# A change to a kernel

A Trainium2 kernel in raw Bass for eight cores. Each change is traced through the code before it is run; then its result is given, and at the end why.

## The inputs

From the reference program:

~~~python
D_MODEL = 1024
BATCH = 4
SEQ = 4096
DEPTH = 4
DEC_BATCH = 8
DEC_SEQ = 32
PAST_LEN = 1024
CHUNK = 64
N_MIXERS = 2
N_SGU_LAYERS = (DEPTH + 1) // 2
N_CONV_LAYERS = DEPTH // 2
SGU_CHUNK = 128
SGU_HEADS = 4
D_SGU_FFN = 6 * D_MODEL
D_SGU = D_SGU_FFN // 2
SGU_HEAD_DIM = D_SGU // SGU_HEADS
CONV_WIDTH = 31
CONV_STATE = CONV_WIDTH - 1
D_FF = -(-8 * D_MODEL // (3 * 256)) * 256
RMS_EPS = 1e-6
LN_EPS = 1e-5
kernel_name = "streaming_gmlp_conformer_conv_hybrid"
def setup_inputs(seed: int = 0) -> dict:
    key = jax.random.key(seed)
    ks = jax.random.split(key, 32)
    f32 = jnp.float32
    def nrm(k, shape, scale):
        return jax.random.normal(k, shape, f32) * scale
    def gain(k, shape):
        return 1.0 + 0.02 * jax.random.normal(k, shape, f32)
    return {
        "x_prompt": nrm(ks[0], (BATCH, SEQ, D_MODEL), 1.0),
        "x_sample": nrm(ks[1], (DEC_BATCH, DEC_SEQ, D_MODEL), 1.0),
        "state_conv": nrm(ks[2], (N_CONV_LAYERS, DEC_BATCH, CONV_STATE, D_MODEL), 0.5),
        "norm_mix_g": gain(ks[3], (DEPTH, D_MODEL)),
        "norm_ffn_g": gain(ks[4], (DEPTH, D_MODEL)),
        "norm_final_g": gain(ks[5], (D_MODEL,)),
        "sgu_w_in": nrm(ks[6], (N_SGU_LAYERS, D_MODEL, D_SGU_FFN), D_MODEL ** -0.5),
        "sgu_b_in": nrm(ks[7], (N_SGU_LAYERS, D_SGU_FFN), 0.02),
        "sgu_ln_g": gain(ks[8], (N_SGU_LAYERS, D_SGU)),
        "sgu_ln_b": nrm(ks[9], (N_SGU_LAYERS, D_SGU), 0.02),
        "sgu_w_s": nrm(ks[10], (N_SGU_LAYERS, SGU_HEADS, SGU_CHUNK, SGU_CHUNK), 0.5 * SGU_CHUNK ** -0.5),
        "sgu_b_s": gain(ks[11], (N_SGU_LAYERS, SGU_HEADS, SGU_CHUNK)),
        "sgu_w_out": nrm(ks[12], (N_SGU_LAYERS, D_SGU, D_MODEL), D_SGU ** -0.5),
        "sgu_b_out": nrm(ks[13], (N_SGU_LAYERS, D_MODEL), 0.02),
        "conv_w_pw1": nrm(ks[14], (N_CONV_LAYERS, D_MODEL, 2 * D_MODEL), D_MODEL ** -0.5),
        "conv_b_pw1": nrm(ks[15], (N_CONV_LAYERS, 2 * D_MODEL), 0.02),
        "conv_w_dw": nrm(ks[16], (N_CONV_LAYERS, CONV_WIDTH, D_MODEL), CONV_WIDTH ** -0.5),
        "conv_b_dw": nrm(ks[17], (N_CONV_LAYERS, D_MODEL), 0.02),
        "conv_ln_g": gain(ks[18], (N_CONV_LAYERS, D_MODEL)),
        "conv_ln_b": nrm(ks[19], (N_CONV_LAYERS, D_MODEL), 0.02),
        "conv_w_pw2": nrm(ks[20], (N_CONV_LAYERS, D_MODEL, D_MODEL), D_MODEL ** -0.5),
        "conv_b_pw2": nrm(ks[21], (N_CONV_LAYERS, D_MODEL), 0.02),
        "ffn_w_gate": nrm(ks[22], (DEPTH, D_MODEL, D_FF), D_MODEL ** -0.5),
        "ffn_w_up": nrm(ks[23], (DEPTH, D_MODEL, D_FF), D_MODEL ** -0.5),
        "ffn_w_down": nrm(ks[24], (DEPTH, D_FF, D_MODEL), D_FF ** -0.5),
    }
~~~

## The kernel

This version passes the check below. Parts that the changes do not touch are left out, as marked.

~~~python
import numpy as np
from contextlib import ExitStack
import concourse.bass as bass
import concourse.mybir as mybir
from concourse.bass_utils import run_bass_kernel_spmd
F32 = mybir.dt.float32
BF16 = mybir.dt.bfloat16
AF = mybir.ActivationFunctionType
ALU = mybir.AluOpType
NCORES = 8
D = 1024
KC = 8
# ... lines 13 to 35 left out
PP_COLS = _off
class Nothing:
    def then_inc(self, sem, n):
        return self
# ... lines 40 to 59 left out
    def wait_ge(self, sem, value):
        if self.raw is not None and self.seen.get(sem.name, 0) < value:
            self.seen[sem.name] = value
            self.raw.wait_ge(sem, value)
# ... lines 64 to 69 left out
    def tick(self, key):
        self.n += self.step
        self.value[key] = self.n
        return self.sem, self.step
    def at(self, key):
        return self.sem, self.value.get(key, 0)
    def last(self):
        return self.sem, self.n
def build_program():
    nc = bass.Bass("TRN2", target_bir_lowering=False)
    def din(name, shape):
        return nc.dram_tensor(name, list(shape), F32, kind="ExternalInput").ap()
    def dout(name, shape):
        return nc.dram_tensor(name, list(shape), F32, kind="ExternalOutput").ap()
# ... lines 84 to 86 left out
    pp_d = din("pp", [128, PP_COLS])
    mask_d = din("mask", [128, 128])
    same_d = din("same", [128, 128])
# ... lines 90 to 105 left out
    with ExitStack() as es:
        def sb(name, shape, dt):
            return es.enter_context(nc.sbuf_tensor(name, list(shape), dt))
        xA = sb("xA", [128, KC, 1152], F32)
        hA = sb("hA", [128, KC, 1152], BF16)
        BIG = sb("BIG", [128, 30720], BF16)
        AUX = sb("AUX", [128, 15872], BF16)
        RING = sb("RING", [128, NSLOT, SLOT], BF16)
        SQ = sb("SQ", [128, 2, KC, 384], BF16)
        FT = sb("FT", [128, 6, 384], F32)
        WSF = sb("WSF", [128, 4, 128], F32)
# ... lines 117 to 119 left out
        SAME = sb("SAME", [128, 128], BF16)
        WT = sb("WT", [128, 32 * 36], BF16)
        ONES = sb("ONES", [128, 128], BF16)
        PPS = sb("PPS", [128, PP_COLS], F32)
# ... lines 124 to 127 left out
        SC = sb("SC", [128, 4, 10], F32)
        EPS = sb("EPS", [128, 2], F32)
        FLAG = sb("FLAG", [128, 1], F32)
        ps = es.enter_context(nc.psum_tensor("ps", [128, 8, 512], F32))
        VS = SQ[:].rearrange("p a k n -> p (a k n)")[:, 0:2 * DSGU].bitcast(F32)
        VN = BIG[:, 0:10 * DSGU].rearrange("p (c n) -> p c n", n=DSGU)
        A_ = BIG[:, 0:22 * 1152].rearrange("p (c n) -> p c n", n=1152)
        GST = [BIG[:, 30720 - KC * 4 * n:30720].rearrange("p (c r n) -> p c r n", c=KC, r=4) for n in NT]
        GSTA = [BIG[:, 30720 - KC * 4 * n:30720].rearrange("p (c n) -> p c n", n=n) for n in NT]
        XT = [BIG[:, 0:KC * 4 * n].rearrange("p (c g n) -> p c g n", c=KC, g=4) for n in NT]
        CB16 = [BIG[:, 0:KC * 4 * NT[i]].rearrange("p (c n) -> p c n", c=KC)[:, :, 0:4 * NO[i]] for i in range(2)]
# ... lines 139 to 147 stand in the diff
        VT = AUX[:, 0:3 * 1024].bitcast(F32).rearrange("p (c n) -> p c n", n=512)
        GB = FT[:, 0:3, :].rearrange("p a n -> p (a n)")[:, 0:1024].rearrange("p (c n) -> p c n", n=512)
        RSB = WSF[:].rearrange("p h i -> p (h i)")
        CO = AUX[:, 0:4480].bitcast(F32).rearrange("p (b g n) -> p b g n", b=2, g=4)
        TW = AUX[:, 4480:4480 + NTW * 1152].rearrange("p (b d m) -> p b d m", b=NTW, d=9)
        CST = AUX[:, 14880:14880 + 2 * KC * 62].bitcast(F32).rearrange("p (c n) -> p c n", n=62)
        WTG = WT[:].rearrange("p (g d x q) -> p g d x q", g=32, d=9, x=1)
        SAMEB = SAME[:].rearrange("p (x c q) -> p x c q", x=1, q=4)
        def squares_of(kc):
            return SQL[:, kc] if kc < 5 else SQE[:, kc - 5]
        def pcol(name, idx):
            o = PP_LAYOUT[name] + idx
            return PPS[:, o:o + 1]
        def count(name, step=1):
            return Count(nc, es, name, step)
        c_mm = count("mm_done")
        c_sq = count("squares")
        c_ln = count("log_ms")
        c_rstd = count("rstd")
# ... lines 167 to 173 left out
        c_lna = count("ln_scalars_act")
        c_hc = count("conv_h")
        c_cst = count("constants")
# ... lines 177 to 194 left out
        c_lnd = count("ln_scalars_dve")
        c_lns = count("ln_sub")
        c_lnm = count("ln_mul")
        d_const = [count("d_const%d" % i, 16) for i in range(5)]
        d_x = {(tt, a): count("d_x%d_%d" % (tt, a), 16) for tt in range(3) for a in range(2)}
        d_y = {(tt, a): count("d_y%d_%d" % (tt, a), 16) for tt in range(3) for a in range(2)}
# ... lines 201 to 219 left out
        def bank(key):
            return group_no[key] % 8
# ... lines 222 to 263 left out
        def v_order(l, chunks):
            out = []
            first = 2 if l == 0 else 0
# ... lines 267 to 272 left out
        def next_site(site):
            kind, layer = site
# ... lines 275 to 277 left out
        def conv_cols(st, tt):
            first = ([0, 64, 160], [0, 96, 192])[st]
            return first[tt], (first + [NO[st]])[tt + 1] - first[tt]
# ... lines 281 to 286 left out
        LN_MEAN, LN_RSTD = (0, 1, 4), (2, 3, 5)
        def wait_x(e, st, site, m, tt):
            kind, layer = site
# ... lines 290 to 293 left out
            else:
                e.wait_ge(*d_x[tt, m // 4].at(st))
        def wait_bank(e, key):
            g = len(group_no)
            group_no[key] = g
            if g - 8 in freed_by:
                e.wait_ge(*freed_by[g - 8])
            return g % 8
        def free_bank(key, where):
            freed_by[group_no[key]] = where
# ... lines 304 to 310 left out
        def pe_stats(e, st, site, tiles, tt):
            c0, n = tiles[tt]
            key = ("norm", st, site, tt)
            b = wait_bank(e, key)
            for kc in range(KC):
                e.wait_ge(*c_sq.at((st, site, tt, kc)))
                mm = e.matmul(ps[:, b, 0:n], lhsT=ONES[:, :], rhs=SQ[:, tt % 2, kc, 0:n],
                              start=(kc == 0), stop=(kc == KC - 1))
            mm.then_inc(*c_mm.tick(key))
# ... lines 320 to 372 left out
        def pe_mix(e, st, l, dc, tiles, chunks):
            hd = dc // 6
            for tt, (c0, n) in enumerate(tiles):
                key = ("mix", st, l, dc, tt)
                b = wait_bank(e, key)
                for off, ci, rows, i0, w in mix_parts(st, c0, n):
                    e.wait_ge(*c_vn.at((st, l, ci)))
# ... lines 380 to 395 left out
        def pe_conv(e, st, layer, tiles_c1, tiles):
            l = layer // 2
            site = ("m", layer)
            for m2 in range(4):
                for tt, (c0, n) in enumerate(tiles_c1):
                    for j in range(2):
                        m = m2 * 2 + j
                        if m == 1 and tt == 0:
                            pe_stats(e, st, site, tiles_c1, 2)
                        for half in range(2):
# ... lines 406 to 409 left out
                            for kc in range(KC):
                                e.wait_ge(*c_h.at((st, site, tt, kc)))
                                mm = e.matmul(ps[:, b, 0:n], lhsT=w[:, kc, j * 128:(j + 1) * 128],
                                              rhs=hA[:, kc, c0:c0 + n], start=(kc == 0), stop=(kc == KC - 1))
                            mm.then_inc(*c_mm.tick(key))
            for gi in range(32):
# ... lines 416 to 420 left out
                for d in range(9):
                    mm = e.matmul(ps[:, b, 0:NO[st]], lhsT=TW[:, gi % NTW, d, :],
                                  rhs=XT[st][:, kc, g, d:d + NO[st]], start=(d == 0), stop=(d == 8))
                mm.then_inc(*c_mm.tick(key))
            ln_banks = {(tt, q): wait_bank(e, ("ln", st, l, tt, q)) for tt in range(3) for q in range(2)}
            for kc in range(KC):
                for tt in range(3):
# ... lines 428 to 441 stand in the diff
            w = ring_view(s, 0, 8, 512)
            off = (m % 4) * 128
            e.wait_ge(*c_hc.at((st, l, kc, tt)))
            mm = e.matmul(ps[:, b, 0:n], lhsT=w[:, kc, off:off + 128], rhs=hA[:, kc, c0:c0 + n],
                          start=(kc == 0), stop=(kc == KC - 1))
            if kc == KC - 1:
                mm.then_inc(*c_mm.tick(key))
        def pe_ln(e, st, l, tt, q, kc, b):
            t0, k = conv_cols(st, tt)
# ... lines 451 to 453 left out
            else:
                e.wait_ge(*c_sq.at((st, ("ln", l), kc)))
                src = squares_of(kc)[:, 0:4 * NO[st]]
            mm = e.matmul(ps[:, b, 0:4 * k].rearrange("p (q n) -> p q n", q=4), lhsT=ONES[:, :],
                          rhs=src.rearrange("p (q n) -> p q n", q=4)[:, :, t0:t0 + k],
                          start=(kc == 0), stop=(kc == KC - 1))
            if kc == KC - 1:
                mm.then_inc(*c_mm.tick(("ln", st, l, tt, q)))
        def pe_ffn(e, st, layer, tiles):
            site = ("f", layer)
            for mb in range(11):
                for tt, (c0, n) in enumerate(tiles):
                    for j in range(2):
                        if mb == 0 and tt == 0 and j == 1:
                            pe_stats(e, st, site, tiles, 2)
                        for half in range(2):
# ... lines 470 to 473 left out
                            for kc in range(KC):
                                e.wait_ge(*c_h.at((st, site, tt, kc)))
                                mm = e.matmul(ps[:, b, 0:n], lhsT=w[:, kc, j * 128:(j + 1) * 128],
                                              rhs=hA[:, kc, c0:c0 + n], start=(kc == 0), stop=(kc == KC - 1))
                            mm.then_inc(*c_mm.tick(key))
            for m, tt in DOWN_ORDER:
                if m == KC - 1 and tt > 0:
                    pe_stats(e, st, next_site(("f", layer)), tiles, tt - 1)
# ... lines 482 to 486 left out
                for kc in range(22):
                    e.wait_ge(*c_glu.at(("a", st, layer, kc, tt)))
                    mm = e.matmul(ps[:, b, 0:n], lhsT=w[:, kc, :], rhs=A_[:, kc, c0:c0 + n],
                                  start=(kc == 0), stop=(kc == 21))
                mm.then_inc(*c_mm.tick(key))
        def prog_pe(e):
            e.wait_ge(*c_cst.at("ones"))
            for st in range(NST):
                plan, t_final = tiles_of(st)
                for layer in range(DEPTH):
# ... lines 497 to 499 left out
                    else:
# ... lines 501 to 506 stand in the diff
                e.wait_ge(*c_mm.at(("norm", st, site, 0)))
            if (st, site, tt) == (1, ("m", 0), 0):
                e.wait_ge(*c_mm.at(("norm", 0, ("z", DEPTH), 2)))
            wait_x(e, st, site, kc, tt)
            e.activation(out=SQ[:, tt % 2, kc, 0:n], in_=xA[:, kc, c0:c0 + n],
                         func=AF.Square).then_inc(*c_sq.tick((st, site, tt, kc)))
        def act_rstd(e, st, site, tiles, tt):
            c0, n = tiles[tt]
            key = ("norm", st, site, tt)
            e.wait_ge(*c_mm.at(key))
            if tt == 2:
                e.wait_ge(*c_rstd.at((st, site, 0)))
                e.wait_ge(*c_h.at((st, site, 0, KC - 1)))
            if (st, site, tt) == (1, ("m", 0), 0):
                e.wait_ge(*c_h.at((0, ("z", DEPTH), 2, KC - 1)))
            e.activation(out=FT[:, tt % 2, 0:n], in_=ps[:, bank(key), 0:n], func=AF.Ln, scale=1.0 / D,
                         bias=EPS[:, 0:1]).then_inc(*c_ln.tick((st, site, tt)))
            free_bank(key, c_ln.at((st, site, tt)))
            e.wait_ge(*c_ln.at((st, site, tt)))
            e.activation(out=FT[:, 2 + tt % 2, 0:n], in_=FT[:, tt % 2, 0:n], func=AF.Exp,
                         scale=-0.5).then_inc(*c_rstd.tick((st, site, tt)))
        def act_norm_by_tile(e, st, site, tiles, first=0, end=3):
            for tt in range(first, end):
                for kc in range(KC):
                    if tt > 0 and kc == 3:
                        act_rstd(e, st, site, tiles, tt - 1)
                    act_square(e, st, site, tiles, tt, kc)
            if end == 3:
                act_rstd(e, st, site, tiles, 2)
# ... lines 536 to 544 stand in the diff
                key = ("v", st, l, nb, ci)
                if ci < 9:
                    dst = VN[0:rows, ci, nb * 512:(nb + 1) * 512]
                else:
                    dst = VS[0:32, nb * 512:(nb + 1) * 512]
                if l == 0 and nb < 2 and (tt, i) in ((0, 0), (1, 0)):
# ... lines 551 to 556 stand in the diff
                             func=AF.Gelu_apprx_tanh).then_inc(*c_vg.tick(key))
                if l == 0 and nb < 2 and tt < 2 and i == 3:
                    act_rstd(e, st, site, t_v, tt + 1)
                if nb == 2 and i == 0:
# ... lines 561 to 563 left out
                    e.activation(out=RSB, in_=ps[:, bank(rs), :], func=AF.Copy).then_inc(*c_rs.tick(rs))
                    free_bank(rs, c_rs.at(rs))
            for g, g0, g1, rows in v_groups(st, chunks):
                e.wait_ge(*c_vsc.at((st, l, g1 - 1, "mv")))
                e.activation(out=SC[0:rows, 0, g0:g1], in_=MV[0:rows, g0:g1, 1], func=AF.Ln,
                             bias=EPS[0:rows, 1:2]).then_inc(*c_vln.tick((st, l, g)))
# ... lines 570 to 575 stand in the diff
                    e.wait_ge(*c_mm.at(key))
                    if dc < NUG:
# ... lines 578 to 580 left out
                    e.activation(out=UG[:, dc % NUG, c0:c0 + n], in_=ps[:, bank(key), 0:n], func=AF.Gelu_apprx_tanh,
                                 bias=pcol("binu", l * 24 + dc)).then_inc(*c_ug.tick(key))
                    free_bank(key, c_ug.at(key))
# ... lines 584 to 586 left out
        def act_conv(e, st, layer, tiles_c1, tiles):
            l = layer // 2
            e.wait_ge(*c_mm.at(("dn", st, layer - 1, KC - 1, 2)))
            if st == 1:
                e.wait_ge(*c_tail.at((0, l, KC - 1)))
                e.wait_ge(*d_const[4].at("pastf"))
                e.activation(out=GSTA[st][:, :, 0:8], in_=TAIL[:, l, :, :],
                             func=AF.Copy).then_inc(*c_past.tick(("prompt", st, l)))
                e.activation(out=GSTA[st][:, :, 272:280], in_=PASTF[:, l, :, :],
                             func=AF.Copy).then_inc(*c_past.tick(("sample", st, l)))
            for m2 in range(4):
                for tt, (c0, n) in enumerate(tiles_c1):
                    for j in range(2):
# ... lines 600 to 603 left out
                        e.activation(out=FT[:, 4 + c_gate.n % 2, 0:n], in_=ps[:, bank(key), 0:n], func=AF.Sigmoid,
                                     bias=pcol("bpw1", l * 16 + 8 + m)).then_inc(*c_gate.tick(key))
                        free_bank(key, c_gate.at(key))
            for gi in range(32):
# ... lines 608 to 611 left out
                e.activation(out=CO[:, gi // 4 % 2, gi % 4, 0:NO[st]], in_=ps[:, bank(key), 0:NO[st]], func=AF.Identity,
                             bias=pcol("bdwq", l * 32 + gi)).then_inc(*c_cc.tick((st, l, gi)))
                free_bank(key, c_cc.at((st, l, gi)))
                if gi % 4 == 3 and gi >= 11:
                    act_conv_square(e, st, l, gi // 4 - 2)
            act_conv_square(e, st, l, KC - 2)
# ... lines 618 to 656 stand in the diff
            e.wait_ge(*c_lnd.at((st, l, tt, "var")))
            e.activation(out=rstd, in_=rstd, func=AF.Ln, bias=EPS[:, 1:2]).then_inc(
                *c_lna.tick((st, l, tt, "log")))
            e.wait_ge(*c_lna.at((st, l, tt, "log")))
            e.activation(out=rstd, in_=rstd, func=AF.Exp, scale=-0.5).then_inc(
                *c_lna.tick((st, l, tt, "rstd")))
        def act_silu(e, st, l, tiles, tt, kcs):
            c0, n = tiles[tt]
            for kc in kcs:
                e.wait_ge(*c_lnm.at((st, l, tt, kc)))
                for col, w, t0 in out_parts(st, tt, c0, n):
                    h = e.activation(out=hA[:, kc, col:col + w].rearrange("p (t q) -> p q t", q=4),
                                     in_=CC[st][:, kc, :].rearrange("p (q n) -> p q n", q=4)[:, :, t0:t0 + w // 4],
                                     func=AF.Silu, scale=pcol("clng", l * 8 + kc), bias=pcol("clnb", l * 8 + kc))
                h.then_inc(*c_hc.tick((st, l, kc, tt)))
        def act_ffn(e, st, layer, tiles):
            for mb in range(11):
                for tt, (c0, n) in enumerate(tiles):
                    for j in range(2):
# ... lines 676 to 678 left out
                        e.activation(out=FT[:, 4 + c_gate.n % 2, 0:n], in_=ps[:, bank(key), 0:n],
                                     func=AF.Silu).then_inc(*c_gate.tick(key))
                        free_bank(key, c_gate.at(key))
            site = next_site(("f", layer))
            for tt in range(2):
                for kc in range(KC - 2):
                    act_square(e, st, site, tiles, tt, kc)
            act_square(e, st, site, tiles, 0, 6)
            act_square(e, st, site, tiles, 0, 7)
            act_square(e, st, site, tiles, 1, 6)
            act_rstd(e, st, site, tiles, 0)
            for kc in range(KC - 2):
                act_square(e, st, site, tiles, 2, kc)
            act_square(e, st, site, tiles, 1, 7)
            act_rstd(e, st, site, tiles, 1)
            act_square(e, st, site, tiles, 2, 6)
            act_square(e, st, site, tiles, 2, 7)
# ... lines 696 to 701 stand in the diff
                for kc in range(KC):
                    act_square(e, st, site, tiles, 0, kc)
                act_rstd(e, st, site, tiles, 0)
# ... lines 705 to 712 left out
        def dve_h(e, st, site, tiles, tt, kcs):
            kind, layer = site
            c0, n = tiles[tt]
            e.wait_ge(*c_rstd.at((st, site, tt)))
            if kind == "z" and st == 1:
                e.wait_ge(*d_cst[0].at(1))
                e.wait_ge(*d_cst[1].at(1))
# ... lines 720 to 726 stand in the diff
            e.wait_ge(*d_ws.at((st, l)))
            e.wait_ge(*d_const[1].at("mask"))
            if (st, l) != (0, 0):
                e.wait_ge(*c_mm.at(("mix", st if l else 0, 1 - l, 23, 2)))
            for hd in range(4):
                e.tensor_tensor(out=WSM[:, hd, :], in0=WSF[:, hd, :], in1=MASK[:],
                                op=ALU.mult).then_inc(*c_wsm.tick((st, l, hd)))
        def dve_sgu(e, st, layer, t_v, tiles):
# ... lines 735 to 743 stand in the diff
                    dve_sgu_first(e, st, 0)
                if i == 0 and nb in (3, 4):
# ... lines 746 to 751 left out
                e.tensor_tensor(out=VT[0:rows, g % 3, :], in0=ps[0:rows, bank(key), :],
                                in1=BV[0:rows, nb * 512:(nb + 1) * 512], op=ALU.add).then_inc(*c_vb.tick(key))
                free_bank(key, c_vb.at(key))
# ... lines 755 to 760 left out
            for g, g0, g1, rows in v_groups(st, chunks):
                e.wait_ge(*c_vrs.at((st, l, g)))
                e.scalar_tensor_tensor(out=SC[0:rows, 3, g0:g1], in0=MV[0:rows, g0:g1, 0], scalar=-1.0,
                                       in1=SC[0:rows, 2, g0:g1], op0=ALU.mult, op1=ALU.mult).then_inc(
                                           *c_vsc.tick((st, l, g, "shift")))
            for (ci, cc0, rows, tt) in chunks:
                e.wait_ge(*c_vsc.at((st, l, 0 if rows == 128 else 1, "shift")))
                e.tensor_scalar(out=VN[0:rows, ci, :], in0=VN[0:rows, ci, :] if ci < 9 else VS[0:32, :],
                                scalar1=SC[0:rows, 2, ci:ci + 1], scalar2=SC[0:rows, 3, ci:ci + 1],
                                op0=ALU.mult, op1=ALU.add).then_inc(*c_vn.tick((st, l, ci)))
            if st == 1:
                e.tensor_scalar(out=VS[0:32, :], in0=VS[0:32, :], scalar1=SC[0:32, 2, 9:10],
                                scalar2=SC[0:32, 3, 9:10], op0=ALU.mult, op1=ALU.add).then_inc(
                                    *c_vs.tick((st, l, "norm")))
            for hd in range(4):
                for mc in range(6):
                    dc = hd * 6 + mc
                    for tt, (c0, n) in enumerate(tiles):
# ... lines 779 to 800 left out
                        e.tensor_tensor(out=UG[:, dc % NUG, c0:c0 + n], in0=FT[:, 4 + par, 0:n],
                                        in1=UG[:, dc % NUG, c0:c0 + n],
                                        op=ALU.mult).then_inc(*c_gated.tick((st, l, dc, tt)))
# ... lines 804 to 812 left out
        def dve_v_stats(e, st, l, group):
            nb, i, ci, cc0, rows, tt = group
            e.wait_ge(*c_vg.at(("v", st, l, nb, ci)))
            cols = slice(nb * 512, (nb + 1) * 512)
            e.bn_stats(out=STATS[0:rows, ci, nb, :], in_=VN[0:rows, ci, cols] if ci < 9 else VS[0:32, cols]).then_inc(
# ... lines 818 to 820 left out
            e.wait_ge(*c_vst.at((st, l, 5, ci)))
            e.bn_aggr(out=MV[0:rows, ci, :],
                      in_=STATS[0:rows, ci, :, :].rearrange("p a b -> p (a b)")).then_inc(
                          *c_vsc.tick((st, l, ci, "mv")))
        def dve_cb(e, st, l, hd):
# ... lines 826 to 828 left out
            for dc in range(6 * hd, 6 * hd + 6):
                e.scalar_tensor_tensor(out=CB[:, dc, :], in0=RSB[:, hd * 128:(hd + 1) * 128],
                                       scalar=pcol("lnb", l * 24 + dc), in1=BSB[:, hd, :],
                                       op0=ALU.mult, op1=ALU.add).then_inc(*c_cb.tick((st, l, dc)))
# ... lines 833 to 847 left out
        def dve_sample(e, st, l, nb):
# ... lines 849 to 851 left out
            e.tensor_tensor(out=VS[0:32, cols], in0=VS[0:32, cols], in1=GB[0:32, 0, :],
                            op=ALU.mult).then_inc(*c_vs.tick((st, l, nb, 0)))
# ... lines 854 to 857 left out
        def dve_conv(e, st, layer, tiles_c1, tiles):
# ... lines 859 to 863 left out
            for m2 in range(4):
                for tt, (c0, n) in enumerate(tiles_c1):
                    for j in range(2):
# ... lines 867 to 873 left out
                        t0 = (c0 - 96) // 4 if st == 0 else 8 + c0 // 4
# ... lines 875 to 878 left out
                        if n > nm:
# ... lines 880 to 893 left out
                            last = e.scalar_tensor_tensor(
                                out=CST[:, m, 30:62], in0=ps[:, b, nm:nm + 32], scalar=pcol("bpw1", l * 16 + m),
                                in1=FT[:, f, nm:nm + 32], op0=ALU.add, op1=ALU.mult)
# ... lines 897 to 900 left out
                        free_bank(key, c_glu.at(("pd", st, l, m, tt)))
                        if (st, l, tt) == (0, 0, 0):
                            e.wait_ge(*c_glu.at(("pd", st, l, m, tt)))
                            e.wait_ge(*d_const[3].at("flag"))
                            e.tensor_scalar(out=GST[st][:, m, :, 0:8], in0=GST[st][:, m, :, 0:8],
                                            scalar1=FLAG[:, 0:1], scalar2=None, op0=ALU.mult).then_inc(
# ... lines 907 to 913 left out
            for gi in range(32):
                if gi + NTW < 32:
                    dve_conv_weights(e, st, l, gi + NTW)
                if gi % 4 == 3 and gi >= 11:
# ... lines 918 to 948 stand in the diff
                            in0=WTG[:, gi].to_broadcast([128, 9, 32, 4]), in1=SAMEB.to_broadcast([128, 9, 32, 4]),
                            op=ALU.mult).then_inc(*c_tw.tick((st, l, gi)))
# ... lines 951 to 954 left out
        def dve_pw2(e, st, layer, tiles, m, tt):
            l = layer // 2
            c0, n = tiles[tt]
            key = ("pw2", st, l, m, tt)
            e.wait_ge(*c_mm.at(key))
            e.wait_ge(*c_x.at(("ffn", st, layer - 1, m, tt)))
            e.scalar_tensor_tensor(
                out=xA[:, m, c0:c0 + n], in0=ps[:, bank(key), 0:n], scalar=pcol("bpw2", l * 8 + m),
                in1=xA[:, m, c0:c0 + n], op0=ALU.add, op1=ALU.add).then_inc(
                    *c_x.tick(("mix", st, layer, m, tt)))
            free_bank(key, c_x.at(("mix", st, layer, m, tt)))
        def dve_ln_var(e, st, l, tt):
            t0, k = conv_cols(st, tt)
            n = 4 * k
            key = ("ln", st, l, tt, 1)
            var = FT[:, LN_RSTD[tt], 0:n]
            e.wait_ge(*c_mm.at(key))
# ... lines 972 to 978 stand in the diff
            for kc in kcs:
# ... lines 980 to 986 stand in the diff
            rstd = FT[:, LN_RSTD[tt], 0:4 * k].rearrange("p (q n) -> p q n", q=4)
            for kc in kcs:
                c = CC[st][:, kc, :].rearrange("p (q n) -> p q n", q=4)[:, :, t0:t0 + k]
                e.wait_ge(*c_lns.at((st, l, tt, kc)))
                e.wait_ge(*c_lna.at((st, l, tt, "rstd")))
                e.tensor_tensor(out=c, in0=c, in1=rstd, op=ALU.mult).then_inc(*c_lnm.tick((st, l, tt, kc)))
        def dve_ffn(e, st, layer, tiles):
            for mb in range(11):
                for tt, (c0, n) in enumerate(tiles):
                    for j in range(2):
# ... lines 997 to 1004 left out
                        e.tensor_tensor(out=A_[:, mc, c0:c0 + n], in0=ps[:, bank(key), 0:n],
                                        in1=FT[:, 4 + c_glu.n % 2, 0:n], op=ALU.mult).then_inc(
                                            *c_glu.tick(c_glu.n + 1))
                        c_glu.value[("a", st, layer, mc, tt)] = c_glu.n
                        free_bank(key, c_glu.at(("a", st, layer, mc, tt)))
# ... lines 1010 to 1012 left out
            for m, tt in DOWN_ORDER:
# ... lines 1014 to 1019 left out
                e.tensor_tensor(out=xA[:, m, c0:c0 + n], in0=ps[:, bank(key), 0:n], in1=xA[:, m, c0:c0 + n],
                                op=ALU.add).then_inc(*c_x.tick(("ffn", st, layer, m, tt)))
                free_bank(key, c_x.at(("ffn", st, layer, m, tt)))
# ... lines 1023 to 1026 left out
            dve_h(e, st, site, tiles, 2, range(KC))
        def prog_dve(e):
# ... lines 1029 to 1036 stand in the diff
                dve_h(e, st, ("m", 0), plan[0][0], 0, range(KC))
                for layer in range(DEPTH):
# ... lines 1039 to 1057 left out
        def prog_pool(e):
            for st in range(NST):
                for layer in range(DEPTH):
# ... lines 1061 to 1066 stand in the diff
                                ring_load(e, ("wu", st, l, idx // 2), [w_in[l, :, idx * 128:idx * 128 + 256]])
                            elif what == "wo":
                                for s in range(2):
# ... lines 1070 to 1076 stand in the diff
                            ring_load(e, ("wp1", st, l, m2), [w_pw1[l, :, m2 * 256:(m2 + 1) * 256],
                                                              w_pw1[l, :, D + m2 * 256:D + (m2 + 1) * 256]])
                        for s in range(2):
                            ring_load(e, ("wp2", st, l, s), [w_pw2[l, :, s * 512:(s + 1) * 512]])
                    for mb in range(11):
                        if layer % 2 == 1 and mb == 0:
                            e.wait_ge(*c_sq.at((st, ("ln", l), KC - 1)))
                        ring_load(e, ("wgu", st, layer, mb), [w_gate[layer, :, mb * 256:(mb + 1) * 256],
                                                              w_up[layer, :, mb * 256:(mb + 1) * 256]])
# ... lines 1086 to 1097 stand in the diff
                        in_=bs_d[l].partition_broadcast(128)).then_inc(*d_bs.tick((st, l)))
            if not first:
                e.wait_ge(*c_mm.at(("conv", ps_, pl_, 31)))
                e.wait_ge(*c_gated.at((ps_, pl_, 23, 2)))
# ... lines 1102 to 1113 stand in the diff
                        e.wait_ge(*c_h.at((st, ("m", layer), 2, KC - 1)))
                    else:
                        e.wait_ge(*c_vs.at((st, l, nb - 1, 1)))
                    for q, row in enumerate((lngr_d, lnbr_d)):
                        e.dma_start(out=GB[0:32, q, :],
                                    in_=row[l, nb * 512:(nb + 1) * 512].partition_broadcast(32)).then_inc(
                                        *d_gb[q].tick((l, nb)))
                e.wait_ge(*c_vs.at((st, l, 5, 1)))
                e.dma_start(out=vout[l], in_=VS[0:32, :]).then_inc(*d_v.tick(l))
        def sp_bias(e, st, l, nb):
            e.dma_start(out=BV[:, nb * 512:(nb + 1) * 512],
                        in_=binv_d[l, nb * 512:(nb + 1) * 512].partition_broadcast(128)).then_inc(
                            *d_bv[nb].tick((st, l)))
        def sp_x(e, st, tt):
            g0, T = ST_COLS[st]
            c0, n = [(0, 384), (384, 384), (768, T - 768)][tt]
            for a in range(2):
                if st == 1:
                    e.wait_ge(*c_h.at((0, ("z", DEPTH), tt, 4 * a + 3)))
                    e.wait_ge(*c_sq.at((0, ("z", DEPTH), tt, 4 * a + 3)))
                e.dma_start(out=xA[:, 4 * a:4 * a + 4, c0:c0 + n],
                            in_=xT[:, 4 * a:4 * a + 4, g0 + c0:g0 + c0 + n]).then_inc(*d_x[tt, a].tick(st))
        def sp_conv(e, st, l):
            for kc in range(KC):
                sp_conv_in(e, st, l, kc)
            for kc in range(KC):
# ... lines 1140 to 1145 stand in the diff
            for tt in range(3):
                e.wait_ge(*c_glu.at(("pd", st, l, kc, tt)))
# ... lines 1148 to 1158 left out
        def sp_conv_out(e, st, l, kc):
# ... lines 1160 to 1165 left out
            for g in range(4):
                e.wait_ge(*c_cc.at((st, l, 4 * kc + g)))
# ... lines 1168 to 1195 stand in the diff
        for prog in programs:
            prog(Engine(None, ""))
# ... lines 1198 to 1224 left out
def kernel(x_prompt, x_sample, state_conv, norm_mix_g, norm_ffn_g, norm_final_g,
# ... lines 1226 to 1230 left out
    pp = np.zeros((128, PP_COLS), np.float32)
# ... lines 1232 to 1250 left out
    same = np.repeat(np.repeat(np.eye(32, dtype=np.float32), 4, axis=1), 4, axis=0)
# ... lines 1252 to 1312 left out
~~~

## The check

Each version is built for the chip and then run in the instruction-level simulator with its race detector on. The run must end, and the outputs must be finite and agree with the reference within bounds. A version can fail by a data race, a semaphore race, a deadlock, NaN or inf, wrong values, a read of memory that it has not written, or a refusal by the build. The simulator fills memory that was never written with NaN and refuses most reads of bytes that still belong to an earlier tile. The race detector takes semaphore waits and drains, with what follows from them, as order. Queue order serves between TensorE's matmuls and transposes, except in the row-tile case below; on another engine it does not order a compute instruction's write after an earlier compute instruction's read, whatever the distance. It also counts as data races, when nothing orders them, two engines on one PSUM bank and 32-partition quadrant, reads included; two matmuls from different row tiles of one tiling mode into one bank and quadrant; and two Pool instructions in which different Q7 cores both read or both write the same 16 partitions, the cores being counted from each operand's start partition. A wait on an engine's compute instruction covers its earlier compute instructions. Most reads of SBUF or PSUM bytes last written under another tensor's name are refused, padding included.

## Change 1, to the kernel above

~~~diff
--- before.py
+++ after.py
@@ -139,9 +139,9 @@
         CC = [BIG[:, 9216:9216 + 2 * KC * 4 * n].bitcast(F32).rearrange("p (c n) -> p c n", c=KC) for n in NO]
         SQE = BIG[:, 27136:27136 + 3 * 1120].rearrange("p (c n) -> p c n", n=1120)
         SQL = SQ[:].rearrange("p a k n -> p (a k n)")[:, 0:5 * 1120].rearrange("p (c n) -> p c n", n=1120)
-        YS = [AUX[:, 0:6144].bitcast(F32).rearrange("p (c n) -> p c n", n=384),
-              AUX[:, 6144:12288].bitcast(F32).rearrange("p (c n) -> p c n", n=384),
-              BIG[:, 0:6144].bitcast(F32).rearrange("p (c n) -> p c n", n=384)]
+        YS = [[t.bitcast(F32).rearrange("p (c n) -> p c n", c=KC) for t in at] for at in (
+            (BIG[:, 25344:29440], AUX[:, 3072:9216], BIG[:, 18432:24576]),
+            (AUX[:, 0:6144], AUX[:, 6144:12288], BIG[:, 0:6144]))]
         UG = AUX[:, 0:NUG * 1152].rearrange("p (c n) -> p c n", n=1152)
         BV = AUX[:, 9216:9216 + 2 * DSGU].bitcast(F32)
         CB = BV.rearrange("p (c n) -> p c n", n=128)
@@ -428,14 +428,18 @@
                     for q in range(2):
                         pe_ln(e, st, l, tt, q, kc, ln_banks[tt, q])
             for tt, (c0, n) in enumerate(tiles):
-                banks = [wait_bank(e, ("pw2", st, l, m, tt)) for m in range(KC)] if tt == 0 else []
-                for kc in range(KC):
-                    for m in range(KC):
-                        if len(banks) == m:
-                            banks.append(wait_bank(e, ("pw2", st, l, m, tt)))
-                        pe_pw2(e, st, l, m, tt, kc, banks[m], c0, n)
-            for tt in range(2):
-                pe_stats(e, st, ("f", layer), tiles, tt)
+                if tt == 0:
+                    banks = [wait_bank(e, ("pw2", st, l, m, 0)) for m in range(KC)]
+                    for kc in range(KC):
+                        for m in range(KC):
+                            pe_pw2(e, st, l, m, tt, kc, banks[m], c0, n)
+                    continue
+                for m in range(KC):
+                    if m == 6:
+                        pe_stats(e, st, ("f", layer), tiles, tt - 1)
+                    b = wait_bank(e, ("pw2", st, l, m, tt))
+                    for kc in range(KC):
+                        pe_pw2(e, st, l, m, tt, kc, b, c0, n)
         def pe_pw2(e, st, l, m, tt, kc, b, c0, n):
             key = ("pw2", st, l, m, tt)
             s = wait_weights(e, ("wp2", st, l, m // 4), key)
@@ -501,6 +505,9 @@
                         pe_conv(e, st, layer, t_a, t_b)
                     pe_ffn(e, st, layer, t_f)
                 pe_stats(e, st, ("z", DEPTH), t_final, 2)
+        def wait_y(e, tt, st):
+            for a in range(2):
+                e.wait_ge(*d_y[tt, a].at(st))
         def act_square(e, st, site, tiles, tt, kc):
             c0, n = tiles[tt]
             if tt == 2:
@@ -536,9 +543,6 @@
         def act_sgu(e, st, layer, t_v, tiles):
             l = layer // 2
             chunks = chunks_of(t_v, st)
-            if (st, l) == (1, 0):
-                for c in d_y.values():
-                    e.wait_ge(*c.at(0))
             site = ("m", layer)
             e.wait_ge(*d_const[0].at("pp"))
             for g, (nb, i, ci, cc0, rows, tt) in enumerate(v_order(l, chunks)):
@@ -551,6 +555,9 @@
                     for kc in range(KC):
                         act_square(e, st, site, t_v, tt + 1, kc)
                 e.wait_ge(*c_vb.at(key))
+                if (st, l, ci) == (1, 0, 6):
+                    for t in (0, 2):
+                        wait_y(e, t, 0)
                 if ci == 9:
                     e.wait_ge(*c_mm.at(("norm", st, site, 2)))
                 e.activation(out=dst, in_=VT[0:rows, g % 3, :],
@@ -570,6 +577,8 @@
                 e.wait_ge(*c_vln.at((st, l, g)))
                 e.activation(out=SC[0:rows, 2, g0:g1], in_=SC[0:rows, 0, g0:g1], func=AF.Exp,
                              scale=-0.5).then_inc(*c_vrs.tick((st, l, g)))
+            if (st, l) == (1, 0):
+                wait_y(e, 1, 0)
             for dc in range(24):
                 for tt, (c0, n) in enumerate(tiles):
                     key = ("u", st, l, dc, tt)
@@ -618,39 +627,33 @@
             e.activation(out=SC[:, 1, 0:1], in_=EPS[:, 1:2], func=AF.Ln)
             act_conv_square(e, st, l, KC - 1)
             for tt in range(3):
-                act_ln_mean(e, st, l, tt)
+                act_ln_mean2(e, st, l, tt)
             for tt in range(3):
                 act_ln_rstd(e, st, l, tt)
+            e.activation(out=SC[:, 1, 0:1], in_=EPS[:, 1:2], func=AF.Silu)
             act_silu(e, st, l, tiles, 0, range(KC))
             act_silu(e, st, l, tiles, 1, range(KC))
+            act_silu(e, st, l, tiles, 2, range(3))
             for kc in range(KC):
                 act_square(e, st, ("f", layer), tiles, 0, kc)
-            act_silu(e, st, l, tiles, 2, range(3))
-            for kc in range(KC):
-                act_square(e, st, ("f", layer), tiles, 1, kc)
             act_silu(e, st, l, tiles, 2, range(3, KC))
             act_rstd(e, st, ("f", layer), tiles, 0)
-            act_rstd(e, st, ("f", layer), tiles, 1)
-            for kc in range(KC):
-                act_square(e, st, ("f", layer), tiles, 2, kc)
-            act_rstd(e, st, ("f", layer), tiles, 2)
+            for tt in (1, 2):
+                for kc in range(KC):
+                    act_square(e, st, ("f", layer), tiles, tt, kc)
+                act_rstd(e, st, ("f", layer), tiles, tt)
         def wait_conv_out(e, st, l, kc):
             e.wait_ge(*d_co[kc % 2].at((st, l, kc)))
         def act_conv_square(e, st, l, kc):
             wait_conv_out(e, st, l, kc)
             e.activation(out=squares_of(kc)[:, 0:4 * NO[st]], in_=CC[st][:, kc, :],
                          func=AF.Square).then_inc(*c_sq.tick((st, ("ln", l), kc)))
-        def act_ln_mean(e, st, l, tt):
+        def act_ln_mean2(e, st, l, tt):
             t0, k = conv_cols(st, tt)
-            n = 4 * k
             key = ("ln", st, l, tt, 0)
-            mean, rstd = FT[:, LN_MEAN[tt], 0:n], FT[:, LN_RSTD[tt], 0:n]
             e.wait_ge(*c_mm.at(key))
-            e.activation(out=mean, in_=ps[:, bank(key), 0:n], func=AF.Copy,
-                         scale=1.0 / D).then_inc(*c_lna.tick((st, l, tt, "mean")))
-            e.activation(out=rstd, in_=ps[:, bank(key), 0:n], func=AF.Square,
+            e.activation(out=FT[:, LN_RSTD[tt], 0:4 * k], in_=ps[:, bank(key), 0:4 * k], func=AF.Square,
                          scale=1.0 / D).then_inc(*c_lna.tick((st, l, tt, "mean2")))
-            free_bank(key, c_lna.at((st, l, tt, "mean2")))
         def act_ln_rstd(e, st, l, tt):
             t0, k = conv_cols(st, tt)
             rstd = FT[:, LN_RSTD[tt], 0:4 * k]
@@ -696,6 +699,7 @@
             act_rstd(e, st, site, tiles, 2)
         def prog_act(e):
             e.wait_ge(*c_cst.at("ones"))
+            e.activation(out=SC[:, 1, 0:1], in_=EPS[:, 1:2], func=AF.Ln)
             for st in range(NST):
                 plan, t_final = tiles_of(st)
                 site, tiles = ("m", 0), plan[0][0]
@@ -720,7 +724,7 @@
             for kc in kcs:
                 wait_x(e, st, site, kc, tt)
                 e.scalar_tensor_tensor(
-                    out=YS[tt][:, kc, 0:n] if kind == "z" else hA[:, kc, c0:c0 + n], in0=xA[:, kc, c0:c0 + n],
+                    out=YS[st][tt][:, kc, 0:n] if kind == "z" else hA[:, kc, c0:c0 + n], in0=xA[:, kc, c0:c0 + n],
                     scalar=pcol(GAIN[kind], (layer % DEPTH) * KC + kc), in1=FT[:, 2 + tt % 2, 0:n],
                     op0=ALU.mult, op1=ALU.mult).then_inc(*c_h.tick((st, site, tt, kc)))
         def dve_sgu_first(e, st, l):
@@ -735,9 +739,6 @@
             l = layer // 2
             chunks = chunks_of(t_v, st)
             groups = v_order(l, chunks)
-            if (st, l) == (1, 0):
-                for c in d_y.values():
-                    e.wait_ge(*c.at(0))
             for g, (nb, i, ci, cc0, rows, tt) in enumerate(groups):
                 key = ("v", st, l, nb, ci)
                 if l == 0 and (nb, i) == (2, 0):
@@ -918,31 +919,43 @@
                     dve_conv_copy(e, st, l, gi // 4 - 2)
             dve_conv_copy(e, st, l, KC - 2)
             dve_conv_copy(e, st, l, KC - 1)
+            dve_ln_mean(e, st, l, 0)
             dve_ln_var(e, st, l, 0)
-            dve_ln_sub(e, st, l, 0, (0, 1))
+            dve_ln_sub(e, st, l, 0, (0,))
+            dve_ln_mean(e, st, l, 1)
             dve_ln_var(e, st, l, 1)
-            dve_ln_sub(e, st, l, 0, (2, 3))
+            dve_ln_sub(e, st, l, 0, (1,))
+            dve_ln_mean(e, st, l, 2)
             dve_ln_var(e, st, l, 2)
-            dve_ln_sub(e, st, l, 0, range(4, KC))
-            dve_ln_mul(e, st, l, 0, range(KC))
-            for tt, pause in ((1, 5), (2, 2)):
-                dve_ln_sub(e, st, l, tt, (0,))
-                for m in range(KC):
-                    if m + 1 < KC:
-                        dve_ln_sub(e, st, l, tt, (m + 1,))
-                    dve_ln_mul(e, st, l, tt, (m,))
-                    if m == pause:
-                        for k in range(KC):
-                            dve_pw2(e, st, layer, tiles, k, tt - 1)
-            for m in range(4):
-                dve_pw2(e, st, layer, tiles, m, 2)
+            dve_ln_run(e, st, l, 0, 0, KC, 2)
+            dve_ln_sub(e, st, l, 1, (0,))
+            dve_ln_run(e, st, l, 1, 0, KC, 1)
+            dve_ln_sub(e, st, l, 2, (0,))
+            dve_ln_run(e, st, l, 2, 0, 3, 1)
+            for m in range(KC):
+                dve_pw2(e, st, layer, tiles, m, 0)
+            dve_ln_run(e, st, l, 2, 3, KC, 1)
+            for m in range(KC):
+                dve_pw2(e, st, layer, tiles, m, 1)
             dve_h(e, st, ("f", layer), tiles, 0, range(KC))
-            for m in range(4, KC):
+            for m in range(KC):
                 dve_pw2(e, st, layer, tiles, m, 2)
             for tt in (1, 2):
                 dve_h(e, st, ("f", layer), tiles, tt, range(KC))
+        def dve_ln_run(e, st, l, tt, first, end, lead):
+            for m in range(first, end):
+                if m + lead < KC:
+                    dve_ln_sub(e, st, l, tt, (m + lead,))
+                dve_ln_mul(e, st, l, tt, (m,))
+        def dve_ln_mean(e, st, l, tt):
+            t0, k = conv_cols(st, tt)
+            key = ("ln", st, l, tt, 0)
+            e.wait_ge(*c_mm.at(key))
+            e.tensor_scalar(out=FT[:, LN_MEAN[tt], 0:4 * k], in0=ps[:, bank(key), 0:4 * k], scalar1=1.0 / D,
+                            scalar2=None, op0=ALU.mult).then_inc(*c_lnd.tick((st, l, tt, "mean")))
         def dve_conv_weights(e, st, l, gi):
             e.wait_ge(*d_wt.at((st, l)))
+            e.wait_ge(*d_const[2].at("same"))
             if gi >= NTW:
                 e.wait_ge(*c_mm.at(("conv", st, l, gi - NTW)))
             e.tensor_tensor(out=TW[:, gi % NTW].rearrange("p d (c q) -> p d c q", q=4),
@@ -972,7 +985,8 @@
             e.wait_ge(*c_lna.at((st, l, tt, "mean2")))
             e.scalar_tensor_tensor(out=var, in0=ps[:, bank(key), 0:n], scalar=1.0 / D, in1=var,
                                    op0=ALU.mult, op1=ALU.subtract).then_inc(*c_lnd.tick((st, l, tt, "var")))
-            free_bank(key, c_lnd.at((st, l, tt, "var")))
+            for q in range(2):
+                free_bank(("ln", st, l, tt, q), c_lnd.at((st, l, tt, "var")))
         def dve_ln_sub(e, st, l, tt, kcs):
             t0, k = conv_cols(st, tt)
             mean = FT[:, LN_MEAN[tt], 0:4 * k].rearrange("p (q n) -> p q n", q=4)
@@ -980,7 +994,7 @@
                 c = CC[st][:, kc, :].rearrange("p (q n) -> p q n", q=4)[:, :, t0:t0 + k]
                 e.wait_ge(*c_sq.at((st, ("ln", l), kc)))
                 e.wait_ge(*c_cs.at((st, l, kc)))
-                e.wait_ge(*c_lna.at((st, l, tt, "mean")))
+                e.wait_ge(*c_lnd.at((st, l, tt, "mean")))
                 e.tensor_tensor(out=c, in0=c, in1=mean, op=ALU.subtract).then_inc(*c_lns.tick((st, l, tt, kc)))
         def dve_ln_mul(e, st, l, tt, kcs):
             t0, k = conv_cols(st, tt)
@@ -1029,8 +1043,6 @@
             e.memset(ONES[:], 1.0)
             e.memset(EPS[:, 0:1], RMS_EPS)
             e.memset(EPS[:, 1:2], LN_EPS).then_inc(*c_cst.tick("ones"))
-            e.wait_ge(*d_const[2].at("same"))
-            e.tensor_copy(out=SAME[:], in_=WSF[:, 0, :]).then_inc(*c_cst.tick("same"))
             e.wait_ge(*d_const[0].at("pp"))
             for st in range(NST):
                 plan, t_final = tiles_of(st)
@@ -1061,6 +1073,9 @@
                     l = layer // 2
                     if layer % 2 == 0:
                         for nb in range(6):
+                            if (st, l) == (0, 0) and nb in (1, 2):
+                                for a in range(2):
+                                    e.wait_ge(*d_x[nb, a].at(0))
                             ring_load(e, ("wv", st, l, nb), [w_in[l, :, DSGU + nb * 512:DSGU + (nb + 1) * 512]])
                         for what, idx in SGU_ORDER:
                             if what == "u" and idx % 2 == 0:
@@ -1070,7 +1085,9 @@
                                     ring_load(e, ("wo", st, l, idx, s),
                                               [w_out[l, idx * 768:(idx + 1) * 768, s * 512:(s + 1) * 512]])
                     else:
-                        if st + l > 0:
+                        if st + l == 0:
+                            e.dma_start(out=SAME[:], in_=same_d).then_inc(*d_const[2].tick("same"))
+                        else:
                             e.wait_ge(*c_tw.at((st if l else 0, 1 - l, 31)))
                         e.dma_start(out=WT[:], in_=wt_d[l]).then_inc(*d_wt.tick((st, l)))
                         for m2 in range(4):
@@ -1086,12 +1103,9 @@
                     for m in range(KC):
                         ring_load(e, ("wd", st, layer, m), [w_down[layer, :, m * 128:(m + 1) * 128]])
         def sp_sgu(e, st, l):
-            layer = 2 * l
             first = (st, l) == (0, 0)
             ps_, pl_ = (st, 0) if l else (0, 1)
-            if first:
-                e.wait_ge(*c_cst.at("same"))
-            else:
+            if not first:
                 e.wait_ge(*c_cb.at((ps_, pl_, 23)))
             e.dma_start(out=WSF[:], in_=wsT_d[l]).then_inc(*d_ws.tick((st, l)))
             e.dma_start(out=BSB[:].rearrange("p h i -> p (h i)"),
@@ -1102,12 +1116,11 @@
                 if ps_ == 1:
                     e.wait_ge(*d_cst[0].at(pl_))
                     e.wait_ge(*d_cst[1].at(pl_))
-                if (st, l) == (1, 0):
-                    for c in d_y.values():
-                        e.wait_ge(*c.at(0))
             for nb in range(6):
-                if not (first and nb == 0):
+                if not (first and nb < 2):
                     sp_bias(e, st, l, nb)
+        def sp_sample(e, st, l):
+            layer = 2 * l
             if st == 1:
                 for nb in range(6):
                     if nb == 0:
@@ -1140,6 +1153,7 @@
                 sp_conv_out(e, st, l, kc)
             if st == 1:
                 e.wait_ge(*c_glu.at(("pd", st, l, KC - 1, 2)))
+                e.wait_ge(*c_sq.at((st, ("ln", l), KC - 1)))
                 e.dma_start(out=convT[:, l, 0, :, :], in_=CST[:, :, 0:30]).then_inc(*d_cst[0].tick(l))
                 e.dma_start(out=convT[:, l, 1, :, :], in_=CST[:, :, 32:62]).then_inc(*d_cst[1].tick(l))
         def sp_conv_in(e, st, l, kc):
@@ -1168,28 +1182,33 @@
                 e.dma_start(out=CC[st][32 * g:32 * g + 32, kc, :].rearrange("p (q n) -> p q n", q=4),
                             in_=CO[:, kc % 2, g, 0:NO[st]]).then_inc(*d_co[kc % 2].tick((st, l, kc)))
         def prog_sp(e):
-            for tt in range(3):
-                sp_x(e, 0, tt)
-                if tt == 0:
-                    e.dma_start(out=PPS[:], in_=pp_d).then_inc(*d_const[0].tick("pp"))
-                    e.dma_start(out=WSF[:, 0, 0:128], in_=same_d).then_inc(*d_const[2].tick("same"))
-                    sp_bias(e, 0, 0, 0)
+            sp_x(e, 0, 0)
+            e.dma_start(out=PPS[:], in_=pp_d).then_inc(*d_const[0].tick("pp"))
+            sp_bias(e, 0, 0, 0)
+            sp_x(e, 0, 1)
+            sp_bias(e, 0, 0, 1)
+            sp_x(e, 0, 2)
             e.dma_start(out=MASK[:], in_=mask_d).then_inc(*d_const[1].tick("mask"))
+            sp_sgu(e, 0, 0)
             e.dma_start(out=FLAG[:], in_=flag_d).then_inc(*d_const[3].tick("flag"))
             e.dma_start(out=PASTF[:], in_=pastT).then_inc(*d_const[4].tick("pastf"))
             for st in range(NST):
                 for l in range(2):
-                    sp_sgu(e, st, l)
+                    if l == 1:
+                        sp_sgu(e, st, l)
+                    sp_sample(e, st, l)
                     sp_conv(e, st, l)
+                if st == 0:
+                    sp_sgu(e, 1, 0)
+                    for tt in range(3):
+                        sp_x(e, 1, tt)
                 _, t_final = tiles_of(st)
                 for tt, (c0, n) in enumerate(t_final):
                     o = c0 - 128 if st == 0 else MAIN1 + c0
                     for a in range(2):
                         e.wait_ge(*c_h.at((st, ("z", DEPTH), tt, 4 * a + 3)))
                         e.dma_start(out=yT[:, 4 * a:4 * a + 4, o:o + n],
-                                    in_=YS[tt][:, 4 * a:4 * a + 4, 0:n]).then_inc(*d_y[tt, a].tick(st))
-                    if st == 0:
-                        sp_x(e, 1, tt)
+                                    in_=YS[st][tt][:, 4 * a:4 * a + 4, 0:n]).then_inc(*d_y[tt, a].tick(st))
             for c in list(d_y.values()) + d_cst + [d_v]:
                 e.wait_ge(*c.last())
         programs = (prog_pe, prog_act, prog_dve, prog_pool, prog_sp)
~~~

### Trace

1. Hunks in diff order.
- `YS` becomes two sets: stage 0 in BIG[25344:29440], AUX[3072:9216], BIG[18432:24576]; stage 1 where `YS` was.
- `pe_conv`: pw2 is kc-major for tile 0 and m-major for tiles 1 and 2, with `pe_stats` of tile tt-1 at m == 6.
- `wait_y` is added; the blanket `d_y` waits leave `act_sgu`, `dve_sgu` and `sp_sgu`; ACT waits at ci 6 and before the u loop.
- ACT: `act_ln_mean2` keeps only the squared mean; silu, square and rstd order changes; dummy Ln and Silu go to SC[:,1,0:1].
- DVE: `dve_ln_mean` writes FT[LN_MEAN] from PSUM; `dve_ln_run` is added; the order of sub, mul and pw2 changes; both ln banks are freed at "var"; sub waits on `c_lnd`.
- SAME is loaded by a Pool DMA instead of through WSF; Pool waits on `d_x` at nb 1 and 2.
- SP: `sp_sgu`/`sp_sample` are split, stage 1 is prefetched, startup is reordered, and the CST output gets one more wait.

2. `YS` sizes. 4096 bf16 are 2048 fp32, which is 8 x 256. Stage 0 uses `o = c0 - 128`, so its first final tile starts at column 128; the `sp_x` boundary at 384 is consistent with n = 256. The other two regions hold 6144 bf16, or 8 x 384. The views fit.

3. Does `YS[0]` hit live data when written? `A_` ends at 22*1152 = 25344, so region 0 is beyond it. Region 2 covers `A_` rows 16 to 21. Its writer waits `c_rstd` of final tile 2, which follows `c_mm` of a `pe_stats` issued after every down matmul. AUX[3072:9216] held CO and TW, whose readers finished in the conv layer. BV starts at 9216, so the prefetch does not touch it. Closed.

4. Does stage 1 overwrite `YS[0]` too soon? VN rows are 3072 wide: ci 6 and 7 are 18432 to 24576, and ci 8 and 9 cover 24576 to 30720. ACT waits on y tiles 0 and 2 at `(st, l, ci) == (1, 0, 6)`, ahead of 7 and 8 if chunks run in order; part of `v_order` is left out. VN row 9 is written by DVE after `c_vrs`, which ACT raises later than that wait. VT is AUX[0:3072] and does not overlap. UG comes after `wait_y(e, 1, 0)`. Nothing in the printed lines opens a race here.

5. SP order. `sp_sgu(1, 0)`, three `sp_x(1, tt)`, then the y DMAs. The `sp_x` waits are on `c_h` and `c_sq` of the final site, which need no y DMA. ACT at ci 6 needs `d_y`, issued after waits already satisfied by then. No cycle.

6. SAME. The Pool DMA casts fp32 `same_d` to bf16, which the Trainium skill's DMA page allows only from GpSimd, the issuer here. `dve_conv_weights` waits `d_const[2].at("same")` before its read. WSF no longer carries the matrix, so `sp_sgu(0, 0)` needs no wait for its copy. The `d_x` waits in Pool depend only on unconditional SP loads. Closed.

7. PE banks in pw2. Call tile 0's groups G to G+7. Six ln banks precede them, so m = 2 to 7 wait on ln groups freed at "var"; DVE reaches all three vars without needing pw2. In tile 1, m 0 to 5 are G+8 to G+13 and stats 0 is G+14, needing G+6. Then m 6 is G+15, and m 7 is G+16, needing G+8, which is freed by `dve_pw2(1, 0)`. DVE runs pw2 of tile 0, the rest of tile 2's ln, then pw2 of tile 1, so that comes. Stats 0 needs the tile 0 squares, which ACT issues after silu of tile 2 kc 0 to 2; the matching muls precede pw2 of tile 0 on DVE.

8. Tile 2: m 0 is G+17; m 5 is G+22, needing stats 0, freed by `c_ln`. Stats 1 is G+23 and m 7 is G+25, needing `dve_pw2(2, 0)`, which follows `dve_h` of tile 0. That needs rstd 0, which ACT reaches after silu of tile 2 kc 3 to 7; their muls come before pw2 of tile 1. `pe_stats` of tile 2 follows in `pe_ffn`. No deadlock.

9. FT reuse. `dve_ln_mean` for tile 2 writes FT[4], read earlier by DVE in the GLU phase. Queue order does not order that write. It waits `c_mm` of an ln group at kc 7, downstream of the conv matmuls, whose inputs were moved by DMAs waiting on `c_glu`. `act_rstd` of tile 0 overwrites FT[0] and FT[2] after `c_mm` of stats 0, which follows DVE's pw2 tile 0 and hence its ln work on tiles 0 and 1. SQ is overwritten by `act_square` after `act_ln_rstd` waited for every "var", each of which waits the q = 1 matmuls. Closed.

10. PSUM reads of the mean group. Previously ACT alone read bank `("ln", st, l, tt, 0)`, twice in its own queue. Now ACT runs:
`e.wait_ge(*c_mm.at(key))`, then `in_=ps[:, bank(key), 0:4 * k], func=AF.Square`.
DVE runs, with the same `key = ("ln", st, l, tt, 0)`:
`e.wait_ge(*c_mm.at(key))`, then `in0=ps[:, bank(key), 0:4 * k]`.
Is either read ordered after the other?

11. Take st 0, l 0, tt 0, where k = 64 and both read 256 columns of one bank on 128 partitions. ACT's preceding work is the dummy Ln and `act_conv_square(KC - 1)`, then `act_ln_mean2(0)`; it waits on no `c_lnd` value. DVE's preceding work is `dve_conv_copy(KC - 1)`, then `dve_ln_mean(0)`; it waits on no mean2 value. The first `c_lna` wait is in `dve_ln_var(0)`, after the mean read was issued. The first `c_lnd` wait on ACT is in `act_ln_rstd(0)`, after all three mean2 reads. The only shared predecessor is the PE increment, which releases both engines together.

12. Can the later tiles be ordered by accident? For tt 1, `dve_ln_mean(1)` follows `dve_ln_var(0)`, which waited for mean2 of tile 0 only. ACT's mean2 of tile 1 is the next ACT instruction and has no link to DVE's mean read. Tile 2 is alike. All three tiles have the hazard, in every conv layer.

13. Do two reads matter? The Trainium skill's PSUM page says ScalarE and VectorE on one bank and quadrant collide, reads against reads included, with an error raised and readers mostly getting wrong data. The check counts the same pair as a data race. Freeing both banks at "var" protects them only against the next PE write. It does not separate these two readers.

14. Remaining places. The dummy Silu reads EPS, initialised before `c_cst`; SC row 1 has no printed consumer. The `c_lnd` "mean" tick precedes the sub waits on it. The CST output's wait on `c_sq` only delays SP; those squares need the d_co DMAs already issued.

15. The ordering changes for `YS`, pw2 and SP hold in the printed lines. The mean split does not: in the first conv layer of stage 0, ACT and DVE read one ln bank with no wait between them, on every schedule. No earlier fault was found, and a detector based on wait order should report this pair first. Forecast: a data race through a PSUM bank conflict.

Verdict before the run: it fails with a data race (chance of passing: 4 in 100).

### Result

The version failed with a data race.

~~~text
PsumBankConflict: PSUM bank conflict (core 0): DVE READ(ps) and the earlier Activation READ(ps) both use PSUM bank 4, partitions 0-31, and nothing orders them: the earlier instruction is Activation instruction #352 and engine DVE is only synchronized with Activation instructions through #349.
Prior Instruction I-29266 : ACT Activation out=[dt.float32@FT_set+768:[[2304, 128], [1, 256]]] in=[dt.float32@ps_set+2048:[[4096, 128], [1, 256]], 0, 0.0009765625, 0] func=ActivationFunctionType.Square  update:S[ln_scalars_act]++1
Current Instruction I-34604 : DVE TensorScalarPtr out=[dt.float32@FT_set:[[2304, 128], [1, 256]]] in=[dt.float32@ps_set+2048:[[4096, 128], [1, 256]], 0.0009765625] op0=AluOpType.mult reverse0=False op1=AluOpType.bypass reverse1=False apply_transpose=False is_tensor_scalar_addr=False is_scalar_tensor_tensor=False is_tensor_tensor_scan=False negate_second_output=False  update:S[ln_scalars_dve]++1
~~~

## Trying a fix

Steps 10 to 12 found this: Activation #352 is the mean2 Square of `act_ln_mean2`, and the DVE TensorScalarPtr is `dve_ln_mean`, both reading 256 columns of bank 4. DVE is synchronized only through #349. The DVE read needs a wait on "mean2", which `dve_ln_var` takes too late.

~~~diff
--- before.py
+++ after.py
@@ -952,4 +952,5 @@
             key = ("ln", st, l, tt, 0)
             e.wait_ge(*c_mm.at(key))
+            e.wait_ge(*c_lna.at((st, l, tt, "mean2")))
             e.tensor_scalar(out=FT[:, LN_MEAN[tt], 0:4 * k], in0=ps[:, bank(key), 0:4 * k], scalar1=1.0 / D,
                             scalar2=None, op0=ALU.mult).then_inc(*c_lnd.tick((st, l, tt, "mean")))
~~~

The wait orders all three mean reads after their squares, in every conv layer. ACT reaches each square after PE's increment and without any `c_lnd` wait, so no cycle arises. The "var" tick still follows both readers of the freed banks. No count or space changes. The remaining risk is a fault hidden behind the first report, in the `YS` reuse, the stage 1 prefetch or left-out lines. Chance of passing: 80 in 100.

The patched version passed the check.

The run confirms that the added wait cures the fault in the simulator; the patched version was not run on a chip. All three tiles are covered, since each calls `dve_ln_mean`. The overlap of the two reads is given up, and that was the fault; the mean stays on DVE. A wait in `act_ln_mean2` on the `c_lnd` "mean" tick is another place that the code shows, untested.

## Why change 1 failed

The rule comes from the check's text: ScalarE and VectorE may not both use one PSUM bank and quadrant unordered, reads included. Before the change ACT made both reads itself, in `act_ln_mean`, and DVE waited on "mean2" or "mean". A chip would be exposed too: the Trainium skill's PSUM page measures overlapping ScalarE and VectorE reads of one bank and quadrant as `PSUM_COLLISION`. Not run on a chip.

The trace in hindsight. Steps 10 and 11 decided it, and both hold. The patched version keeps the `YS` regions, the pw2 bank order, the SP prefetch and the SAME load, so its pass settles the doubts of steps 3 to 9 for the simulator. Step 4 leaned on the left-out part of `v_order`, and step 2 inferred n = 256 for the first final tile. Step 12 extends the hazard to tiles 1 and 2; the message reports one pair, whose operands are those of tile 0, so that part rests on the code. No second fault showed.

To carry over. When one of two accesses to a PSUM bank and quadrant, reads included, moves to another engine, check that waits or drains order the two, directly or through other engines; a shared wait on the matmul before both, or freeing the bank after both, does not separate them.
